# Expert-key scoring: query normalisation moved into centred keys and a scaled score copy, with a reordered start of the plan

A Trainium2 kernel in raw Bass, reviewed for correctness before it was run.

## The reference

~~~python
import math
import jax, jax.numpy as jnp
from jax import lax
import numpy as np
D_MODEL = 1024
BATCH = 1
SEQ = 512
DEPTH = 1
DEC_BATCH = 8
DEC_SEQ = 1
PAST_LEN = 4096
PAGE_SIZE = 128
PLE_DIM = 256
A_WIDTH = D_MODEL
A_GROUPS = 8
A_GROUP_DIM = A_WIDTH // A_GROUPS
A_CHUNK = 128
GLA_HEADS = 4
GLA_DK = D_MODEL // 2 // GLA_HEADS
GLA_DV = D_MODEL // GLA_HEADS
GLA_RANK = 16
GLA_TAU = 16.0
GLA_CHUNK = 16
PEER_HEADS = 8
PEER_NKEYS = 128
PEER_N = PEER_NKEYS * PEER_NKEYS
PEER_DKEY = 256
PEER_TOPK = 16
PEER_BLOCK = 128
DEEPNORM_ALPHA = (2.0 * DEPTH) ** 0.25
DEEPNORM_BETA = (8.0 * DEPTH) ** -0.25
LN_EPS = 1e-5
IN_SIZES = (A_WIDTH, A_WIDTH, GLA_HEADS * GLA_DK, GLA_HEADS * GLA_DK, GLA_HEADS * GLA_DV, GLA_HEADS * GLA_DV, GLA_RANK, D_MODEL, D_MODEL)
IN_COLS = sum(IN_SIZES)
kernel_name = 'hybrid_gmlp_gla_peer_decoder_step'
def _layernorm(x, g, b):
    xf = x.astype(jnp.float32)
    mu = jnp.mean(xf, axis=-1, keepdims=True)
    var = jnp.mean(jnp.square(xf - mu), axis=-1, keepdims=True)
    return ((xf - mu) * lax.rsqrt(var + LN_EPS) * g + b).astype(x.dtype)
def _chunk_spatial_gate(u, v, w_s, b_s):
    bsz, L, _ = v.shape
    c = min(L, A_CHUNK)
    n = L // c
    mask = jnp.tril(jnp.ones((c, c), dtype=bool))
    w = jnp.where(mask, w_s[:, :c, :c], 0)
    vc = v.reshape(bsz, n, c, A_GROUPS, A_GROUP_DIM)
    z = jnp.einsum('gts,bnsgd->bntgd', w, vc) + b_s[:, :c].T[:, :, None]
    return u * z.reshape(bsz, L, A_WIDTH)
def _gla_chunk(S, qkvg):
    q, k, v, g = qkvg
    c = q.shape[1]
    b = jnp.cumsum(g, axis=1)
    o_inter = jnp.einsum('bthk,bhkv->bthv', q * jnp.exp(b), S)
    mask = jnp.tril(jnp.ones((c, c), dtype=bool))[None, :, :, None, None]
    diff = b[:, :, None] - b[:, None, :]
    decay = jnp.where(mask, jnp.exp(jnp.minimum(diff, 0.0)), 0.0)
    att = jnp.einsum('bthk,bshk,btshk->bhts', q, k, decay)
    o = o_inter + jnp.einsum('bhts,bshv->bthv', att, v)
    b_last = b[:, -1]
    S_new = jnp.exp(b_last)[..., None] * S + jnp.einsum('bshk,bshv->bhkv', k * jnp.exp(b_last[:, None] - b), v)
    return S_new, o
def _gla(q, k, v, g, S0):
    bsz, L = q.shape[:2]
    c = math.gcd(L, GLA_CHUNK)
    n = L // c
    def to_chunks(t):
        return jnp.moveaxis(t.reshape(bsz, n, c, *t.shape[2:]), 1, 0)
    S_fin, o = lax.scan(_gla_chunk, S0, (to_chunks(q), to_chunks(k), to_chunks(v), to_chunks(g)))
    o = jnp.moveaxis(o, 0, 1).reshape(bsz, L, GLA_HEADS, GLA_DV)
    return o, S_fin
def _peer(x, w_q, keys, u_tab, v_tab):
    bsz, L, d = x.shape
    T = bsz * L
    blk = math.gcd(T, PEER_BLOCK)
    half = PEER_DKEY // 2
    keys_f = keys.astype(jnp.float32)
    def block(xb):
        q = (xb @ w_q).reshape(blk, PEER_HEADS, 2, half).astype(jnp.float32)
        mu = jnp.mean(q, axis=-1, keepdims=True)
        q = (q - mu) * lax.rsqrt(jnp.mean(jnp.square(q - mu), axis=-1, keepdims=True) + LN_EPS)
        s = jnp.einsum('thpd,hpnd->thpn', q, keys_f)
        s1, i1 = lax.top_k(s[:, :, 0], PEER_TOPK)
        s2, i2 = lax.top_k(s[:, :, 1], PEER_TOPK)
        cand = (s1[..., :, None] + s2[..., None, :]).reshape(blk, PEER_HEADS, PEER_TOPK * PEER_TOPK)
        sc, ci = lax.top_k(cand, PEER_TOPK)
        e1 = jnp.take_along_axis(i1, ci // PEER_TOPK, axis=-1)
        e2 = jnp.take_along_axis(i2, ci % PEER_TOPK, axis=-1)
        idx = e1 * PEER_NKEYS + e2
        gate = jax.nn.softmax(sc, axis=-1)
        h = jax.nn.gelu(jnp.einsum('thkd,td->thk', u_tab[idx], xb).astype(jnp.float32))
        w = (gate * h).astype(xb.dtype)
        return jnp.einsum('thk,thkd->td', w, v_tab[idx])
    y = lax.map(block, x.reshape(T // blk, blk, d))
    return y.reshape(bsz, L, d)
def _layer(x, p, S0, w_in, w_s, b_s, ln_v_g, ln_v_b, w_gk, b_gk, gla_norm_g, w_br_a, w_br_b, w_o,
           ln1_g, ln1_b, peer_wq, peer_keys, peer_u, peer_v, ln2_g, ln2_b, w_pe, w_pg):
    bsz, L, _ = x.shape
    proj = x @ w_in
    splits = np.cumsum(IN_SIZES)[:-1].tolist()
    ua, va, q, k, v, r, gk_low, g_a, g_b = jnp.split(proj, splits, axis=-1)
    va_n = _layernorm(jax.nn.gelu(va), ln_v_g, ln_v_b)
    y_a = _chunk_spatial_gate(jax.nn.gelu(ua), va_n, w_s, b_s)
    qf = q.reshape(bsz, L, GLA_HEADS, GLA_DK).astype(jnp.float32) * (GLA_DK ** -0.5)
    kf = k.reshape(bsz, L, GLA_HEADS, GLA_DK).astype(jnp.float32)
    vf = v.reshape(bsz, L, GLA_HEADS, GLA_DV).astype(jnp.float32)
    log_a = jax.nn.log_sigmoid((gk_low @ w_gk + b_gk).astype(jnp.float32)).reshape(bsz, L, GLA_HEADS, GLA_DK) / GLA_TAU
    o, S_new = _gla(qf, kf, vf, log_a, S0.astype(jnp.float32))
    o = o * lax.rsqrt(jnp.mean(jnp.square(o), axis=-1, keepdims=True) + LN_EPS) * gla_norm_g.astype(jnp.float32)
    y_b = jax.nn.silu(r) * o.reshape(bsz, L, GLA_HEADS * GLA_DV).astype(x.dtype)
    m = jax.nn.sigmoid(g_a) * (y_a @ w_br_a) + jax.nn.sigmoid(g_b) * (y_b @ w_br_b)
    x1 = _layernorm(DEEPNORM_ALPHA * x + m @ w_o, ln1_g, ln1_b)
    x2 = _layernorm(DEEPNORM_ALPHA * x1 + _peer(x1, peer_wq, peer_keys, peer_u, peer_v), ln2_g, ln2_b)
    x3 = x2 + (p @ w_pe) * jax.nn.sigmoid(x2 @ w_pg)
    c = min(L, A_CHUNK)
    return x3, S_new, va_n[:, L - c:]
def setup_inputs(seed: int = 0) -> dict:
    key = jax.random.key(seed)
    ks = jax.random.split(key, 32)
    def nrm(k, shape, scale):
        return jax.random.normal(k, shape, jnp.float32) * scale
    return {
        'x_prompt': nrm(ks[0], (BATCH, SEQ, D_MODEL), 1.0),
        'x_sample': nrm(ks[1], (DEC_BATCH, DEC_SEQ, D_MODEL), 1.0),
        'state_gla': nrm(ks[2], (DEPTH, DEC_BATCH, GLA_HEADS, GLA_DK, GLA_DV), 0.5),
        'p_prompt': nrm(ks[3], (DEPTH, BATCH, SEQ, PLE_DIM), 1.0),
        'p_sample': nrm(ks[4], (DEPTH, DEC_BATCH, DEC_SEQ, PLE_DIM), 1.0),
        'w_in': nrm(ks[5], (DEPTH, D_MODEL, IN_COLS), D_MODEL ** -0.5),
        'w_s': nrm(ks[6], (DEPTH, A_GROUPS, A_CHUNK, A_CHUNK), A_CHUNK ** -0.5),
        'b_s': 1.0 + nrm(ks[7], (DEPTH, A_GROUPS, A_CHUNK), 0.1),
        'ln_v_g': 1.0 + nrm(ks[8], (DEPTH, A_WIDTH), 0.05),
        'ln_v_b': nrm(ks[9], (DEPTH, A_WIDTH), 0.02),
        'w_gk': nrm(ks[10], (DEPTH, GLA_RANK, GLA_HEADS * GLA_DK), GLA_RANK ** -0.5),
        'b_gk': nrm(ks[11], (DEPTH, GLA_HEADS * GLA_DK), 0.1),
        'gla_norm_g': 1.0 + nrm(ks[12], (DEPTH, GLA_DV), 0.05),
        'w_br_a': nrm(ks[13], (DEPTH, A_WIDTH, D_MODEL), A_WIDTH ** -0.5),
        'w_br_b': nrm(ks[14], (DEPTH, GLA_HEADS * GLA_DV, D_MODEL), (GLA_HEADS * GLA_DV) ** -0.5),
        'w_o': nrm(ks[15], (DEPTH, D_MODEL, D_MODEL), DEEPNORM_BETA * D_MODEL ** -0.5),
        'ln1_g': 1.0 + nrm(ks[16], (DEPTH, D_MODEL), 0.05),
        'ln1_b': nrm(ks[17], (DEPTH, D_MODEL), 0.02),
        'peer_wq': nrm(ks[18], (DEPTH, D_MODEL, PEER_HEADS * PEER_DKEY), D_MODEL ** -0.5),
        'peer_keys': nrm(ks[19], (DEPTH, PEER_HEADS, 2, PEER_NKEYS, PEER_DKEY // 2), (PEER_DKEY // 2) ** -0.5),
        'peer_u': nrm(ks[20], (DEPTH, PEER_N, D_MODEL), D_MODEL ** -0.5),
        'peer_v': nrm(ks[21], (DEPTH, PEER_N, D_MODEL), DEEPNORM_BETA),
        'ln2_g': 1.0 + nrm(ks[22], (DEPTH, D_MODEL), 0.05),
        'ln2_b': nrm(ks[23], (DEPTH, D_MODEL), 0.02),
        'w_pe': nrm(ks[24], (DEPTH, PLE_DIM, D_MODEL), PLE_DIM ** -0.5),
        'w_pg': nrm(ks[25], (DEPTH, D_MODEL, D_MODEL), D_MODEL ** -0.5),
    }
def reference(x_prompt, x_sample, state_gla, p_prompt, p_sample, w_in, w_s, b_s, ln_v_g, ln_v_b, w_gk, b_gk,
              gla_norm_g, w_br_a, w_br_b, w_o, ln1_g, ln1_b, peer_wq, peer_keys, peer_u, peer_v, ln2_g, ln2_b,
              w_pe, w_pg):
    yp, ys = x_prompt, x_sample
    gla_p, gla_s, cv_p, cv_s = [], [], [], []
    for i in range(DEPTH):
        params = (w_in[i], w_s[i], b_s[i], ln_v_g[i], ln_v_b[i], w_gk[i], b_gk[i], gla_norm_g[i], w_br_a[i],
                  w_br_b[i], w_o[i], ln1_g[i], ln1_b[i], peer_wq[i], peer_keys[i], peer_u[i], peer_v[i],
                  ln2_g[i], ln2_b[i], w_pe[i], w_pg[i])
        s0_prompt = jnp.zeros((x_prompt.shape[0], GLA_HEADS, GLA_DK, GLA_DV), jnp.float32)
        yp, sp, vp = _layer(yp, p_prompt[i], s0_prompt, *params)
        ys, ss, vs = _layer(ys, p_sample[i], state_gla[i], *params)
        gla_p.append(sp)
        gla_s.append(ss)
        cv_p.append(vp)
        cv_s.append(vs)
    return (yp, ys, jnp.stack(gla_p), jnp.stack(gla_s), jnp.stack(cv_p), jnp.stack(cv_s))
_drawn_inputs = setup_inputs
def setup_inputs(seed=0):
    import zlib
    import numpy as np
    out = dict(_drawn_inputs(seed))
    spreads = {}
    factors = {'ln_v_b': 2.857, 'ln2_b': 3.224}
    for name, (base, spread) in spreads.items():
        noise = np.random.default_rng([zlib.crc32(name.encode()), seed]).standard_normal(out[name].shape)
        drawn = base * np.exp(spread * noise) if base else spread * noise
        out[name] = __import__('jax').numpy.asarray(drawn.astype(out[name].dtype))
    for name, factor in factors.items():
        out[name] = (out[name] * factor).astype(out[name].dtype)
    return out
~~~

## The kernel before

This version passed the check below.

Parts that the change does not touch are left out, as marked.

~~~python
import math
from contextlib import ExitStack
import concourse.bass as bass
from concourse import mybir
F32 = mybir.dt.float32
U32 = mybir.dt.uint32
ALU = mybir.AluOpType
ACT = mybir.ActivationFunctionType
AX = mybir.AxisListType
D = 1024
T, S = 512, 8
N = T + S
NT = T // 128
KC = D // 128
G = 8
H, DK, DV, RANK = 4, 128, 256, 16
PH, NK, TOPK = 8, 128, 16
SLOTS = PH * TOPK
EPS = 1e-5
ALPHA = 2.0 ** 0.25
TAU = 16.0
NEG = -3.0e38
BC = 256
BLOCKS = [f"{name}{i}" for name, width in (("q", H * DK), ("k", H * DK), ("v", D), ("va", D), ("ua", D), ("r", D),
                                           ("ga", D), ("gb", D), ("bra", D), ("brb", D)) for i in range(width // BC)]
TILES = ((0, 1), (2, 3, NT))
NG = (256, 256 + S)
CW = 256 + S
RING = 4
ROUTE_PARTS = 7
AHEAD = 4
ITERS = NT * PH
UB, VB = 6, 8
LAG = 4
LATE, END = 15, ITERS - 1
FIRST_SUMS = {(1, 3): 0, (1, 6): 4, (1, 10): 8, (1, 15): 12}
FIRST_V = {divmod(k - 3, TOPK): k for k in range(VB)} | {(1, k + 1): k for k in range(VB, 12)} | {(1, k + 2): k for k in (12, 13)} | {
    (2, k - 14): k for k in (14, 15)}
X2_OF_FIRST = 2 * PH
PAIR = 2 * TOPK
LAST_PAIR = ITERS // 2 - 1
PARTS, PT, PC = 4, 32, 256
SAMPLE_ROUTES_AT = 19
SAMPLE_DOTS_AT, SAMPLE_SUMS_AT = 26, 28
REST_AT = {0: 18, 1: 20, 2: 27, NT: 30}
# ... lines 46 to 109 left out
def cost(e):
# ... lines 111 to 115 left out
    return 1.0
def spread_over(events, first, last):
    table, total, run = {}, sum(cost(e) for e in events), 0.0
    start = first[0] * TOPK + first[1]
# ... lines 120 to 124 left out
    return table
def turn(g, name, j):
    return [("job", g, name, half, j) for half in range(2)]
def rest(j):
# ... lines 129 to 132 left out
DENSE = [(2, 6), (NT, 0), (2, 7), (NT, 1), (3, 0), (3, 1), (3, 2)]
# ... lines 134 to 164 left out
        at = {0: 0, 2: 1, 3: 2}
        if i in at:
            out += finish_part(c - 1)[at[i]:at[i] + (2 if i == 3 else 1)]
    return out
def plan():
    x1 = [[("x1", j, part) for part in range(2)] for j in range(NT + 1)]
    wo = [[("job", 0, "wo", i, j) for i in range(4)] for j in TILES[0]]
    wq = [("job", 0, "wq", i, j) for j in TILES[0] for i in range(PH)]
    first, second = choice(0, 0), choice(0, 1)
    out = mixers(0) + wo[0] + x1[0] + wo[1][:2] + turn(0, "t1", 0) + wq[:1] + first[:2] + wq[1:2] + first[2:4]
    out += second[:2] + first[4:5] + second[2:3] + first[5:] + second[3:4] + wo[1][2:3] + second[4:5]
    out += wo[1][3:] + wq[2:3] + second[5:6]
    close = out_rows(1) + [e for j in TILES[1] for e in x1[j]]
    close += [e for j in TILES[1] for e in turn(1, "t1", j)]
    wq2 = queries(1)
    behind = spread_over(wq[3:PH] + turn(0, "t1", 1) + wq[PH:] + mixers(1) + close + wq2[:1], (-1, 0), (13, 6))
    behind.update(spread_over(wq2[1:], (13, 10), (15, 15)))
    behind.setdefault((END, 10), []).append(("order", NT - 1))
    for k, e in enumerate(spread_norm("norm2")):
        behind[LATE, 2 + 2 * k] = behind.get((LATE, 2 + 2 * k), []) + [e]
# ... lines 185 to 239 left out
PLAN = plan()
JOB = {e: n for n, e in enumerate(e for e in PLAN if e[0] == "job")}
ON_DVE = ("kv", "ot", "outer", "brb", "z", "bra", "wo", "pe", "row", "ssum")
ACT_DONE = {e: n + 1 for n, e in enumerate(e for e in JOB if e[2] not in ON_DVE)}
DVE_DONE = {e: n + 1 for n, e in enumerate(e for e in JOB if e[2] in ON_DVE)}
JOB_AT = list(JOB)
BANKS = 3
FIRST = 32 - S
HELD_BLOCKS = [("wo", i, half) for i in range(2) for half in range(2)] + [("wq", 0, 0), ("wq", 0, 1), ("wq", 1, 0), ("wq", 3, 1)]
HELD_FROM = {("job", 0, "va", i, 1): i for i in range(4)}
# ... lines 250 to 257 left out
STREAM = stream_of(0) + stream_of(1)
AT = {b: s for s, b in enumerate(STREAM)}
HELD = {b: n for n, b in enumerate(HELD_BLOCKS)}
def last_job(b):
    return max(n for e, n in JOB.items() if e[1:3] == b[:2] and e[3] // (2 if b[1] in ("wo", "wq") else 1) == b[2])
def numbers(keys):
    return {k: n for n, k in enumerate(keys)}
ROUTE = numbers(e[1:3] for e in PLAN if e[0] == "route" and e[3] == 0)
LN = numbers(e[:2] for e in PLAN if e[0] in ("vln", "x1", "x2") and e[2] == 0)
X2 = numbers(e[1] for e in PLAN if e[0] == "x2" and e[2] == 0)
REST = numbers(e[1] for e in PLAN if e[0] == "order")
PT_IN = {j: 16 * (REST[j] + 1) for j in REST}
U_SAMPLE, V_SAMPLE = (SAMPLE_DOTS_AT + 1) * TOPK, (SAMPLE_SUMS_AT - 1) * TOPK
# ... lines 271 to 289 left out
U_LATE, V_LATE, V_END = u_number(LATE + 1, 0), v_number(LATE - 1, 0), v_number(END - 1, 4)
EARLY_FROM, EARLY_TO = u_number(1, 3), u_number(5, 0)
EARLY = [UB + 2, UB + 3]
U_PLACE = places(UB, u_number(ITERS - 1, TOPK - 1) + 1, {EARLY_FROM: EARLY, U_LATE: [UB, UB + 1]},
                 {slot: EARLY_TO for slot in EARLY})
U_LAST = sorted((m, slot) for slot, m in {p[0]: m for m, p in enumerate(U_PLACE)}.items() if slot not in EARLY)
V_PLACE = places(VB, v_number(ITERS - 1, TOPK - 1) + 1,
# ... lines 297 to 299 left out
def decoder_step(nc, x_all, x_t, state, p_t, w_blk, w_gkl, w_gk, b_gk, ws_t, ws0, b_s, lnv_g, lnv_b, gn_g,
                 w_o, ln1_g, ln1_b, w_q, keys_t, u_tab, v_tab, ln2_g, ln2_b, w_pe, w_pg,
                 y_all, st_p, st_s, cv_p, cv_s):
    with ExitStack() as ctx:
        def sem(name):
            return ctx.enter_context(nc.semaphore(name))
        def tensor(name, shape, dt=F32):
            return ctx.enter_context(nc.sbuf_tensor(name, shape, dt))
        WORDS = 51944
# ... lines 309 to 324 left out
        TW = KC * CW
        O_RING = room(RING * 2048)
# ... lines 327 to 331 left out
        O_LNA = room(2 * D)
        lna_g, lna_b = at(O_LNA, D), at(O_LNA + D, D)
        ln2g, ln2b = lna_g, lna_b
        O_WS = place[0]
# ... lines 336 to 342 left out
        O_HELD = place[0] - 4 * 2048
        held_wide = [at(O_HELD + 2048 * i, KC // 2, 512) for i in range(4)]
        assert 4 * 2048 <= VB * D
        O_PAD = place[0]
        wpadV = [take(PAIR, 32) for _ in range(2)]
        Q = [take(PH, 256) for _ in range(2)]
# ... lines 349 to 352 left out
        O_X, O_QK, O_R = room(TW), room(TW), room(TW)
# ... lines 354 to 356 left out
        O_L = room(2592)
# ... lines 358 to 372 left out
        idxS, gatesS = at(O_L + 1024, 2, TOPK, dtype=U32), at(O_L + 1056, 2, TOPK)
        idxT, gateT = at(O_L + 1088, PAIR, dtype=U32), at(O_L + 1120, PAIR)
        wpad = at(O_L + 1280, S, S)
        hS, aS = (at(O_L + 1344 + S * i, S) for i in range(2))
        qS = at(O_L + 1392, 2, 256)
        vbuf.append(at(O_WS, D))
        ubuf += [at(O_WS + D + D * i, D) for i in range(2)]
        vbuf += ubuf
        ubuf += [at(O_LNA + D * i, D) for i in range(2)]
        z_bias = Q[1].rearrange("p a b -> p (a b)")[:, 0:G * 128].rearrange("p (a b) -> p a b", a=G)
        hS2 = at(O_L + 1376, 2, S)
        same_row = mask
        y_base = Q[0].rearrange("p a b -> p (a b)")[:, 0:D]
        part_stats, quarter = aP[:, 0:24].rearrange("p (a b) -> p a b", a=PARTS), aP[:, 32:32 + PARTS]
        x2Tp = x2T.rearrange("p a b -> p (a b)")
        def piece(c):
            return slice(PC * c, PC * c + PC)
        def block(i):
            return slice(PT * i, PT * i + PT)
        def values(j):
            return x1[:, 2 + j % 2, :] if j < NT else x1[:, NT, :]
        def q_of(j, h):
            return Q[j % 2][:, h, :] if j < NT else qS[:, h, :]
        ident = tensor("ident", [128, 128])
# ... lines 397 to 421 left out
        Y = ctx.enter_context(nc.psum_tensor("Y", [128, 2, 512], F32))
        PJ = ctx.enter_context(nc.psum_tensor("PJ", [128, BANKS, 512], F32))
        R = ctx.enter_context(nc.psum_tensor("R", [128, 512], F32))
        Z = [Y[:, c % 2, 0:PC] for c in range(PARTS)]
        XD = ctx.enter_context(nc.psum_tensor("XD", [128, 1024], F32))
# ... lines 427 to 430 left out
        lnv_in, ln1_in, ln2_in, keys_in = (sem(n) for n in ("lnv_in", "ln1_in", "ln2_in", "keys_in"))
        xr_in = [sem(f"xr_in{j}") for j in range(NT + 1)]
        wpg_in, wpe_in, pt_in, pt_ok = sem("wpg_in"), sem("wpe_in"), sem("pt_in"), sem("pt_ok")
        s0_in, s0_out = [sem(f"s0_in{i}") for i in range(2)], [sem(f"s0_out{i}") for i in range(2)]
        const_ok, cst_v, pool_chain, act_chain, dve_chain = (sem(n) for n in (
            "const_ok", "cst_v", "pool_chain", "act_chain", "dve_chain"))
        pj_done, pj_act, pj_dve = sem("pj_done"), sem("pj_act"), sem("pj_dve")
        soft_part, mid_ok, fac_ok, ent_ok, e_ok, qk_ok = (sem(n) for n in (
            "soft_part", "mid_ok", "fac_ok", "ent_ok", "e_ok", "qk_ok"))
        clear_ok = sem("clear_ok")
        att_ok, s_ok, ms_ok, sdo_ok, on_ok, kpad_ok, qpad_ok, s0_new = (sem(n) for n in (
            "att_ok", "s_ok", "ms_ok", "sdo_ok", "on_ok", "kpad_ok", "qpad_ok", "s0_new"))
        var_ok, sd_ok, vn_ok, m_ok, x1_ok, x2_ok = (sem(n) for n in ("var_ok", "sd_ok", "vn_ok", "m_ok", "x1_ok", "x2_ok"))
        varr_ok, sdr_ok, nmr_ok, qn_ok, qt_done, qt_ok, s_done, sc_ok, exp_in, exp_ok, route_ok, idxv_ok = (sem(n) for n in (
            "varr_ok", "sdr_ok", "nmr_ok", "qn_ok", "qt_done", "qt_ok", "s_done", "sc_ok", "exp_in", "exp_ok", "route_ok", "idxv_ok"))
        u_in = [sem(f"u_in{i}") for i in range(len(ubuf))]
        v_in = [sem(f"v_in{i}") for i in range(len(vbuf))]
        u_used, v_used, h_ok, g_ok, w_ok, wpv_ok, ap_ok, y_done, y_read = (sem(n) for n in (
            "u_used", "v_used", "h_ok", "g_ok", "w_ok", "wpv_ok", "ap_ok", "y_done", "y_read"))
        hs_ok, gs_ok, wpad_ok, ids_ok = (sem(n) for n in ("hs_ok", "gs_ok", "wpad_ok", "ids_ok"))
        base_ok, masks_ok, compact_ok, z_done, pst_ok, mixed, pvar_ok, psd_ok, px2_ok = (sem(n) for n in (
            "base_ok", "masks_ok", "compact_ok", "z_done", "pst_ok", "mixed", "pvar_ok", "psd_ok", "px2_ok"))
        rows_out = sem("rows_out")
        x3_ok, em_ok, cv_out, stp_out, y_out = (sem(n) for n in ("x3_ok", "em_ok", "cv_out", "stp_out", "y_out"))
# ... lines 455 to 458 left out
        def _(sp):
# ... lines 460 to 496 left out
            for j in range(2):
                sp.dma_start(x1[:, j, :], x_all[cols(j), :]).then_inc(xr_in[j], 16)
            sp.dma_start(keysT, keys_t).then_inc(keys_in, 16)
            both = {}
            for s, b in enumerate(STREAM):
                both.setdefault(last_job(b), []).append(s)
            for e in PLAN:
                if e in HELD_FROM:
# ... lines 505 to 508 left out
                    src = (w_o if name == "wo" else w_q)[i]
                    sp.dma_start(held_wide[m], src[:, 4 * half:4 * half + 4, :]).then_inc(held_in[m], 16)
                if e[0] == "job":
                    for s in both.get(JOB[e], []):
# ... lines 513 to 580 left out
        def _(pool):
# ... lines 582 to 600 left out
            def gather_v(m, rows_of):
# ... lines 602 to 604 left out
                elif slot > VB:
                    pool.wait_ge(u_used, dict((s, u) for u, s in U_LAST)[slot - VB - 1] + 1)
                pool.indirect_dma_start(vbuf[slot], None, v_tab, bass.IndirectOffsetOnAxis(rows_of, 0)).then_inc(
                    v_in[slot], 16)
            for n in range(-1, ITERS + 2):
                if n == 1:
                    pool.wait_ge(pj_done, JOB["job", 0, "wq", 1, 1] + 1)
                    for pad in wpadV:
                        pool.memset(pad, 0.0).then_inc(clear_ok, 1)
                if n + 1 < ITERS:
                    pool.wait_ge(route_ok, ROUTE[divmod(n + 1, PH)] + 1)
                if n == SAMPLE_DOTS_AT:
                    pool.wait_ge(ids_ok, 2)
# ... lines 618 to 620 left out
                for k in range(TOPK if n <= ITERS else LAG):
# ... lines 622 to 629 left out
                    if (m, i) == (0, 0):
                        pool.wait_ge(pj_done, JOB["job", 0, "wo", 3, 1] + 1)
                    if i == 0:
                        pool.wait_ge(idxv_ok, m // 2 + 1)
                    if m == SAMPLE_SUMS_AT - 1 and i % 8 == 0:
                        for b in range(i // 2, i // 2 + 4):
# ... lines 636 to 645 left out
        def _(act):
# ... lines 647 to 651 left out
            def evacuate(e):
# ... lines 653 to 656 left out
                if name == "low":
                    act.activation(gkl[:, 0:ng], src[0:RANK, 0:ng], ACT.Copy).then_inc(pj_act, 1)
                elif name == "decay":
                    act.activation(logT[:, i, 0:ng], src[:, 0:ng], ACT.Identity, bias=bgk[:, i:i + 1]).then_inc(pj_act, 1)
                elif name in ("q", "k"):
                    act.activation(qkT[:, (0 if name == "q" else H) + 2 * i + c, 0:ng], src[:, 0:ng], ACT.Copy,
                                   scale=DK ** -0.5 if name == "q" else 1.0).then_inc(pj_act, 1)
                elif name == "r":
                    if (i, c) == (0, 0):
# ... lines 666 to 673 left out
                elif name == "v":
                    p = rows(c)
                    act.activation(values(c)[0:p, BC * i:BC * i + BC], src[0:p, 0:BC], ACT.Copy).then_inc(pj_act, 1)
                elif name == "va":
                    p = rows(c)
# ... lines 679 to 681 left out
                elif name == "wq":
                    p = rows(c)
                    if c == NT:
                        act.wait_ge(x1_ok, NT + 1)
                        b = slice(i % 4 * 32, i % 4 * 32 + 32)
                        act.activation(qS[b, i // 4, :], src[b, 0:256], ACT.Copy).then_inc(pj_act, 1)
                        return
                    if g:
                        act.wait_ge(qt_done, ROUTE[c - 2, PH - 1] + 1)
                    act.activation(q_of(c, i), src[:, 0:256], ACT.Copy).then_inc(pj_act, 1)
                elif name == "att":
                    act.wait_ge(att_ok, 2 * c + i + 1)
                    act.activation(knat, src[:, 256:512].rearrange("p (a b) -> p a b", a=2), ACT.Copy).then_inc(pj_act, 1)
                elif name == "o":
                    act.wait_ge(qk_ok, 2 * g + 2)
                    head_outputs(c, 2 * i, 2, 128, src)
                elif name == "sk":
                    act.activation(knatS, src[0:S, :].rearrange("p (a b) -> p a b", a=H), ACT.Copy).then_inc(pj_act, 1)
                elif name == "os":
                    head_outputs(NT, i, 1, S, src)
                elif name in ("normv", "norm1", "norm2"):
                    dst = (lna_g, lna_b)[i][:, 512 * c:512 * c + 512]
                    act.activation(dst, src, ACT.Copy).then_inc(pj_act, 1)
                elif name in ("t1", "t2"):
                    p = rows(c)
                    dst = x1T[:, 4 * i:4 * i + 4, local(c)] if name == "t1" else x2T[:, 4 * i:4 * i + 4, 0:p]
                    act.activation(dst, src.rearrange("p (a b) -> p a b", a=4)[:, :, 0:p], ACT.Copy).then_inc(pj_act, 1)
                elif name == "part turn":
                    act.activation(x2Tp[:, piece(i)], src[:, 0:PC], ACT.Copy).then_inc(pj_act, 1)
                elif name == "part gate":
                    act.wait_ge(x3_ok, 4 * REST[NT - 1])
# ... lines 713 to 717 left out
            def soft_logs(g):
                act.wait_ge(pj_act, ACT_DONE["job", g, "decay", H - 1])
                tmp, src = rT[:, 0:H, 0:NG[g]], logT[:, :, 0:NG[g]]
                link(act.activation(tmp, src, ACT.Abs))
                link(act.activation(tmp, tmp, ACT.Exp, scale=-1.0))
                act.activation(tmp, tmp, ACT.Ln, bias=1.0).then_inc(soft_part, 1)
            def decays(j):
                g = group(j)
                if j == TILES[g][0]:
                    act.wait_ge(mid_ok, g + 1)
                    f = slice(2 * g, 2 * g + 2 + g)
                    act.activation(fac[:, f, :], fac[:, f, :], ACT.Exp, scale=1.0 / TAU).then_inc(fac_ok, 1)
                if j == NT:
                    act.activation(egT[:, :, :], logT[:, :, 256:CW], ACT.Exp, scale=1.0 / TAU).then_inc(e_ok, 1)
                    return
                if j % 2:
# ... lines 734 to 739 left out
                last.then_inc(e_ok, 1)
            def head_outputs(j, first, n, p, src):
                for i in range(n):
                    last = act.activation(oN[j % 2][0:p, first + i, :], src[0:p, i * DV:(i + 1) * DV], ACT.Square,
                                          accum_out=ss[0:p, j % 2, first + i:first + i + 1])
                link(last)
                act.activation(oN[j % 2][0:p, first:first + n, :], src[0:p, 0:n * DV].rearrange("p (a b) -> p a b", a=n),
                               ACT.Copy).then_inc(pj_act, 1)
            def route(j, h, part):
                r, q = ROUTE[j, h], q_of(j, h)
                if part == 0:
                    act.wait_ge(varr_ok, r + 1)
                    act.activation(sdR[:, :], mvR[:, :, 1:2].rearrange("p a b -> p (a b)"), ACT.Sqrt).then_inc(sdr_ok, 1)
                elif part == 1:
                    act.wait_ge(nmr_ok, r + 1)
                    for i in range(2):
                        half = q[:, 128 * i:128 * i + 128]
                        act.activation(half, half, ACT.Identity, scale=rsR[:, i:i + 1],
                                       bias=mvR[:, i, 0:1]).then_inc(qn_ok, 1)
                elif part == 5:
                    act.wait_ge(exp_in, r + 1)
                    act.activation(ex[:, :], top[:, :], ACT.Exp, bias=soft[:, 0:1],
                                   accum_out=soft[:, 1:2]).then_inc(exp_ok, 1)
            def turned(j, h):
                r = ROUTE[j, h]
                act.wait_ge(qt_done, r + 1)
                act.activation(qT, R[:, 0:256].rearrange("p (a b) -> p a b", a=2), ACT.Copy).then_inc(qt_ok, 1)
            def take_scores(j, h):
                r = ROUTE[j, h]
                act.wait_ge(s_done, r + 1)
                if r:
                    act.wait_ge(route_ok, r)
                act.activation(scores, R[:, 256:512].rearrange("p (a b) -> p a b", a=2), ACT.Copy).then_inc(sc_ok, 1)
            def spread(m):
                act.wait_ge(w_ok, m + 1)
                if m >= 2:
                    act.wait_ge(v_used, v_number(2 * m - 3, TOPK - 1) + 1)
                act.wait_ge(clear_ok, 2)
                for j in range(4):
                    b = slice(32 * j, 32 * j + 32)
                    dst = wpadV[m % 2].rearrange("p a b -> p (a b)").rearrange("p (c x) -> p c x", c=4)
                    last = act.activation(dst[b, :, 8 * j:8 * j + 33 * 7 + 1:33],
# ... lines 782 to 794 left out
            def order(j):
# ... lines 796 to 799 left out
                if j == NT:
                    act.activation(pT[:, :, 0:p], p_read[:, :, 0:p], ACT.Copy).then_inc(pt_ok, 1)
                    return
                for c in range(2):
# ... lines 804 to 854 left out
        def _(v):
            chain = [0]
            def count(ins):
                chain[0] += 1
                ins.then_inc(dve_chain, 1)
            def link(ins):
                count(ins)
                v.wait_ge(dve_chain, chain[0])
            v.wait_ge(const_ok, 5)
            v.tensor_scalar(aP.rearrange("p (c j i) -> p c j i", c=4, j=4),
                            ident[:, :].rearrange("p (j c i) -> p c j i", c=4, j=4), ALPHA, None, ALU.mult).then_inc(ap_ok, 1)
            def constants():
                v.wait_ge(ws_in, 16)
                v.wait_ge(row_in, 48)
                v.tensor_tensor(wsT, wsT, mask.unsqueeze(1).broadcast_to([128, G, 128]), ALU.mult).then_inc(cst_v, 1)
                v.tensor_copy(bs0[:, :, :], bsrow.rearrange("p (a b) -> p a b", a=G)[:, :, 0:1].broadcast_to(
                    [1, G, S])).then_inc(cst_v, 1)
                v.tensor_tensor(dg[:, :, :], ident[0:S, 0:S].unsqueeze(1).broadcast_to([S, G, S]),
                                w00[:, :].unsqueeze(2).broadcast_to([S, G, S]), ALU.mult).then_inc(cst_v, 1)
            def scan(g):
                v.wait_ge(soft_part, g + 1)
# ... lines 876 to 896 left out
            def decayed(j):
# ... lines 898 to 900 left out
                if j == TILES[1][0]:
# ... lines 902 to 905 left out
                    v.sem_inc(ent_ok, 1)
                v.wait_ge(pj_act, ACT_DONE["job", g, "k", 1, 1])
                v.wait_ge(e_ok, j + 1)
                count(v.tensor_tensor(qkT[:, 0:H, local(j)], qkT[:, 0:H, local(j)], Ep, ALU.mult))
                link(v.tensor_tensor(qkT[:, H:2 * H, local(j)], qkT[:, H:2 * H, local(j)], Em, ALU.mult))
                v.sem_inc(qk_ok, 1)
            def output_norm(j):
                p = rows(j)
                v.wait_ge(pj_act, ACT_DONE["job", group(j), "o", 1, j] if j < NT else ACT_DONE["job", 1, "os", H - 1, NT])
                v.tensor_scalar(ss[0:p, j % 2, :], ss[0:p, j % 2, :], 1.0 / DV, EPS, ALU.mult, ALU.add).then_inc(ms_ok, 1)
                v.wait_ge(sdo_ok, j + 1)
                link(v.reciprocal(ss[0:p, j % 2, :], sdO[0:p, :]))
                v.tensor_tensor(oN[j % 2][0:p], oN[j % 2][0:p], ss[0:p, j % 2, :].unsqueeze(2).broadcast_to([p, H, DV]),
                                ALU.mult).then_inc(on_ok, 1)
            def sample_head(h):
                v.wait_ge(pj_act, ACT_DONE["job", 1, "sk", 0, NT])
                v.wait_ge(e_ok, NT + 1)
                if h:
                    v.wait_ge(pj_done, JOB["job", 1, "outer", h - 1, 3] + 1)
                v.tensor_tensor(kpad, knatS[:, h, :].unsqueeze(1).broadcast_to([S, S, 128]),
                                ident[0:S, 0:S].unsqueeze(2).broadcast_to([S, S, 128]), ALU.mult).then_inc(kpad_ok, 1)
            def sample_query(h):
                if h:
                    v.wait_ge(pj_done, JOB["job", 1, "os", h - 1, NT] + 1)
                v.tensor_copy(qpad[:, :, :].rearrange("p a b -> p (a b)")[:, 0:S * S:S + 1],
                              qkT[:, h, 256:CW]).then_inc(qpad_ok, 1)
            def layernorm(what, j, part):
                p, i = rows(j), int(what == "x2")
                t = values(j)[0:p] if what == "vln" else x1[0:p, j, :]
                if part == 0:
                    if what == "vln":
                        v.wait_ge(pj_act, ACT_DONE["job", group(j), "va", 3, j])
                    elif what == "x1":
                        v.wait_ge(pj_dve, DVE_DONE["job", group(j), "wo", 3, j])
                    elif j == NT:
                        v.wait_ge(pj_dve, DVE_DONE["job", 1, "ssum", 1, 1])
# ... lines 942 to 945 left out
                    link(v.bn_aggr(mv[i][0:p, :], bn[i][0:p].rearrange("p a b -> p (a b)")))
                    v.tensor_scalar(mv[i][0:p, 1:2], mv[i][0:p, 1:2], EPS, None, ALU.add).then_inc(var_ok, 1)
                    return
                loaded, n, gain, shift, done = {
# ... lines 950 to 954 left out
                if what == "x2" or group(j):
                    name = {"vln": "normv", "x1": "norm1", "x2": "norm2"}[what]
                    v.wait_ge(pj_act, ACT_DONE["job", 1, name, 1, 1])
                else:
                    v.wait_ge(loaded, n)
# ... lines 960 to 998 left out
            def combine(e):
# ... lines 1000 to 1020 left out
                if name == "ot":
                    p = rows(c)
                    v.wait_ge(pj_act, ACT_DONE["job", g, "r", 3, 1])
                    t = src.rearrange("p (a b) -> p a b", a=4)
                    for q in range(2):
# ... lines 1026 to 1045 left out
                if name == "z":
                    p = rows(c)
                    v.wait_ge(pj_act, ACT_DONE["job", g, "ua", 3, 1])
                    t = uaT[:, 4 * i:4 * i + 4, local(c)]
                    z = src[:, 0:4 * p].rearrange("p (a b) -> p a b", a=4)
# ... lines 1051 to 1056 left out
                if name == "row":
# ... lines 1058 to 1066 left out
                    if (i, c) == (S - 1, 1):
                        v.tensor_tensor(hS, hS2[:, 0, :], hS2[:, 1, :], ALU.add).then_inc(hs_ok, 1)
                    return
                if name == "ssum":
# ... lines 1071 to 1073 left out
                    v.scalar_tensor_tensor(out=t, in0=t, scalar=1.0 if c else ALPHA, in1=src[0:S, :], op0=ALU.mult,
                                           op1=ALU.add).then_inc(pj_dve, 1)
                    return
                if name == "brb":
                    v.wait_ge(pj_act, ACT_DONE["job", g, "gb", i, c])
                    t = gbT[:, 2 * i + c, 0:NG[g]]
                    v.tensor_tensor(t, t, src[:, 0:NG[g]], ALU.mult).then_inc(pj_dve, 1)
                elif name == "bra":
                    v.wait_ge(pj_act, ACT_DONE["job", g, "ga", i, c])
                    t, b = gaT[:, 2 * i + c, 0:NG[g]], gbT[:, 2 * i + c, 0:NG[g]]
                    v.tensor_tensor(t, t, src[:, 0:NG[g]], ALU.mult).then_inc(pj_dve, 1)
                    v.wait_ge(pj_dve, n)
                    v.tensor_tensor(t, t, b, ALU.add).then_inc(m_ok, 1)
                elif name == "wo":
                    p = rows(c)
                    v.wait_ge(xr_in[c], 16)
                    t = x1[0:p, c, 256 * i:256 * i + 256]
                    v.scalar_tensor_tensor(out=t, in0=t, scalar=ALPHA, in1=src[0:p, 0:256], op0=ALU.mult,
                                           op1=ALU.add).then_inc(pj_dve, 1)
                else:
                    p = rows(c)
                    v.wait_ge(pj_act, ACT_DONE["job", g, "pg", i, c])
                    s, t = sg[0:p, 256 * i:256 * i + 256], x1[0:p, c, 256 * i:256 * i + 256]
                    v.tensor_tensor(s, s, src[0:p, 0:256], ALU.mult).then_inc(pj_dve, 1)
                    v.wait_ge(pj_dve, n)
                    v.tensor_tensor(t, t, s, ALU.add).then_inc(x3_ok, 1)
            def top16(vals16, inds16, src):
                link(v.max(vals16[:, 0:8], src))
                link(v.max_index(inds16[:, 0:8], vals16[:, 0:8], src))
                link(v.match_replace(src, vals16[:, 0:8], src, NEG))
                link(v.max(vals16[:, 8:16], src))
                link(v.max_index(inds16[:, 8:16], vals16[:, 8:16], src))
            def route(j, h, part):
                p, r, q = 128, ROUTE[j, h], q_of(j, h)
                if part == 0:
                    if r:
                        v.wait_ge(qn_ok, 2 * r)
                    last = h if j < NT else 4 * h + 3
                    v.wait_ge(pj_act, ACT_DONE["job", group(j), "wq", last, j])
                    count(v.bn_stats(bnR[0:p, 0, :], q[0:p, 0:128]))
                    link(v.bn_stats(bnR[0:p, 1, :], q[0:p, 128:256]))
                    count(v.bn_aggr(mvR[0:p, 0, :], bnR[0:p, 0, :]))
                    link(v.bn_aggr(mvR[0:p, 1, :], bnR[0:p, 1, :]))
                    v.tensor_scalar(mvR[0:p, :, 1:2], mvR[0:p, :, 1:2], EPS, None, ALU.add).then_inc(varr_ok, 1)
                elif part == 1:
                    v.wait_ge(sdr_ok, r + 1)
                    link(v.reciprocal(rsR[0:p, :], sdR[0:p, :]))
                    mean = mvR[:, :, 0:1].rearrange("p a b -> p (a b)")
                    v.scalar_tensor_tensor(out=mean, in0=mean, scalar=-1.0, in1=rsR[:, :], op0=ALU.mult,
                                           op1=ALU.mult).then_inc(nmr_ok, 1)
                elif part == 2:
                    v.wait_ge(sc_ok, r + 1)
                    top16(vals[0:p, 0, :], inds[0:p, 0, :], scores[0:p, 0, :])
                elif part == 3:
                    top16(vals[0:p, 1, :], inds[0:p, 1, :], scores[0:p, 1, :])
                    v.tensor_copy(indf[0:p], inds[0:p])
                elif part == 4:
                    link(v.tensor_tensor(cand[0:p].rearrange("p (a b) -> p a b", a=TOPK),
                                         vals[0:p, 0, :].unsqueeze(2).broadcast_to([p, TOPK, TOPK]),
# ... lines 1133 to 1146 left out
                else:
                    v.wait_ge(exp_ok, r + 1)
                    link(v.reciprocal(soft[0:p, 2:3], soft[0:p, 1:2]))
                    m = (j * PH + h) % AHEAD
# ... lines 1151 to 1161 left out
            def dot(n, k):
                m = u_number(n, k)
                if n % PH == 0 and k == 0:
                    v.wait_ge(x1_ok, n // PH + 1)
                    link(v.tensor_copy(XD[:, :], x1[:, n // PH, :]))
                slot, before, _ = U_PLACE[m]
                v.wait_ge(u_in[slot], 16 * (before + 1))
                t = ubuf[slot]
                v.tensor_tensor_reduce(out=t, in0=t, in1=XD[:, :], scale=1.0, scalar=0.0, op0=ALU.mult,
                                       op1=ALU.add, accum_out=hraw[:, n % 2, k:k + 1]).then_inc(u_used, 1)
                if k == TOPK - 1:
                    v.wait_ge(u_used, m + 1)
# ... lines 1174 to 1182 left out
            for e in PLAN:
# ... lines 1184 to 1207 left out
                elif what == "gate":
                    q = piece(args[0])
                    v.wait_ge(em_ok, 1)
                    v.wait_ge(pj_act, ACT_DONE["job", 1, "part gate", args[0]])
                    link(v.tensor_tensor(sg[:, q], sg[:, q], XD[:, q], ALU.mult))
                    v.tensor_tensor(x1[:, NT - 1, q], x1[:, NT - 1, q], sg[:, q], ALU.add).then_inc(x3_ok, 1)
                elif what == "masks":
                    masks()
# ... lines 1216 to 1242 left out
        def _(pe):
# ... lines 1244 to 1251 left out
            def job(e):
# ... lines 1253 to 1305 left out
                elif name == "part gate":
                    pe.wait_ge(pj_act, ACT_DONE["job", 1, "part turn", i])
                    for k in range(KC):
                        chunk = PC * i + 128 * (k % 2) + PT * (k // 2)
# ... lines 1310 to 1326 left out
                elif name == "o":
                    pe.wait_ge(att_ok, 2 * c + i + 1)
                    pe.wait_ge(pj_act, ACT_DONE["job", g, "v", 3, c])
                    if c:
                        pe.wait_ge(s_ok, 2 * (c - 1) + i + 1)
# ... lines 1332 to 1339 left out
                elif name == "kv":
                    pe.wait_ge(pj_act, ACT_DONE["job", g, "att", i, c])
                    for a in range(2):
                        h = 2 * i + a
# ... lines 1344 to 1382 left out
                    p = rows(c)
                    if name == "t1":
                        pe.wait_ge(x1_ok, c + 1)
                    else:
                        pe.wait_ge(x2_ok, 2 * X2[c] + i + 1)
                    for a in range(4):
                        k = 4 * i + a
                        last = nc.tensor.transpose(out[:, a * 128:a * 128 + p], x1[0:p, c, k * 128:(k + 1) * 128],
                                                   ident[0:p, 0:p])
                elif name == "row":
                    pe.wait_ge(x1_ok, NT + 1)
                    last = mm(out, ident[0:S, i:i + 1].broadcast_to([S, 128]), x1[0:S, NT, 512 * c:512 * c + 512], start=True,
                              stop=True)
                elif name == "ssum":
                    pe.wait_ge(wpad_ok, 1)
                    for b in range(4 * c, 4 * c + 4):
                        m = v_sample(b)
                        slot, before, _ = V_PLACE[m]
                        pe.wait_ge(v_in[slot], 16 * (before + 1))
# ... lines 1402 to 1410 left out
                    for k in range(KC):
                        last = mm(out[:, 0:ng], w[:, k, 128 * c:128 * c + 128], src[:, k, 0:ng], start=k == 0,
                                  stop=k == KC - 1)
                last.then_inc(pj_done, 1)
                if name == "ssum" and i:
                    pe.wait_ge(pj_done, n + 1)
                    pe.sem_inc(v_used, 4)
            def turn_queries(j, h):
                r, q = ROUTE[j, h], q_of(j, h)
                pe.wait_ge(qn_ok, 2 * r + 2)
                if r:
                    pe.wait_ge(sc_ok, r)
                for i in range(2):
                    last = nc.tensor.transpose(R[:, i * 128:i * 128 + 128], q[:, 128 * i:128 * i + 128], ident[:, :])
                last.then_inc(qt_done, 1)
            def make_scores(j, h):
                r = ROUTE[j, h]
                pe.wait_ge(qt_ok, r + 1)
                pe.wait_ge(keys_in, 16)
                for i in range(2):
                    out = R[:, 256 + i * 128:384 + i * 128]
                    if j < NT:
                        last = mm(out, qT[:, i, :], keysT[:, 2 * h + i, :], start=True, stop=True)
                        continue
                    for a in range(4):
                        b = slice(32 * a, 32 * a + 32)
                        last = mm(out[b], qT[:, i, b], keysT[:, 2 * (4 * h + a) + i, :], start=True, stop=True)
                last.then_inc(s_done, 1)
            def sums(n, k):
                d = n * TOPK + k
# ... lines 1441 to 1497 left out
            for e in PLAN:
# ... lines 1499 to 1509 left out
                elif what == "mix":
                    pe.wait_ge(masks_ok, 1)
                    pe.wait_ge(pst_ok, args[0] + 1)
                    mm(R[:, 0:6 * PARTS], same_row, part_stats, start=True, stop=True).then_inc(mixed, 1)
                elif what == "sums":
                    sums(*args)
def kernel(**inputs):
# ... lines 1517 to 1564 left out
    for name, t in ins.items():
        arrays[f"in_{name}"] = np.ascontiguousarray(t)
        aps.append(nc.dram_tensor(f"in_{name}", t.shape, F32, kind="ExternalInput").ap())
    for name, shape in outs.items():
        aps.append(nc.dram_tensor(f"out_{name}", shape, F32, kind="ExternalOutput").ap())
# ... lines 1570 to 1577 left out
~~~

## The change

The routing step normalised each query half (subtract the mean, multiply by the reciprocal deviation) before transposing it and scoring it against the keys. The change uses linearity. The keys are centred once along the key dimension by four matmuls with I − 1/128, and the reciprocal deviation is applied per token when the scores are copied out of PSUM. Raw queries can then be transposed as soon as they are projected, so the statistics chain leaves the path to the first scores, and two ScalarE passes and one VectorE operation per route disappear. The start of the plan is reordered to use this.

~~~diff
--- before.py
+++ after.py
@@ -170,10 +170,11 @@
     x1 = [[("x1", j, part) for part in range(2)] for j in range(NT + 1)]
     wo = [[("job", 0, "wo", i, j) for i in range(4)] for j in TILES[0]]
     wq = [("job", 0, "wq", i, j) for j in TILES[0] for i in range(PH)]
     first, second = choice(0, 0), choice(0, 1)
-    out = mixers(0) + wo[0] + x1[0] + wo[1][:2] + turn(0, "t1", 0) + wq[:1] + first[:2] + wq[1:2] + first[2:4]
-    out += second[:2] + first[4:5] + second[2:3] + first[5:] + second[3:4] + wo[1][2:3] + second[4:5]
+    keys = [("job", 0, "keys", i) for i in range(4)]
+    out = mixers(0) + wo[0] + keys + x1[0] + wo[1][:1] + turn(0, "t1", 0) + wq[:1] + first[2:3] + first[:2] + first[3:4] + wq[1:2]
+    out += second[:2] + first[4:5] + second[2:3] + first[5:] + second[3:4] + wo[1][1:3] + second[4:5]
     out += wo[1][3:] + wq[2:3] + second[5:6]
     close = out_rows(1) + [e for j in TILES[1] for e in x1[j]]
     close += [e for j in TILES[1] for e in turn(1, "t1", j)]
     wq2 = queries(1)
@@ -378,8 +379,9 @@
         vbuf.append(at(O_WS, D))
         ubuf += [at(O_WS + D + D * i, D) for i in range(2)]
         vbuf += ubuf
         ubuf += [at(O_LNA + D * i, D) for i in range(2)]
+        center = Q[0][:, PH - 1, 0:128]
         z_bias = Q[1].rearrange("p a b -> p (a b)")[:, 0:G * 128].rearrange("p (a b) -> p a b", a=G)
         hS2 = at(O_L + 1376, 2, S)
         same_row = mask
         y_base = Q[0].rearrange("p a b -> p (a b)")[:, 0:D]
@@ -436,14 +438,15 @@
             "const_ok", "cst_v", "pool_chain", "act_chain", "dve_chain"))
         pj_done, pj_act, pj_dve = sem("pj_done"), sem("pj_act"), sem("pj_dve")
         soft_part, mid_ok, fac_ok, ent_ok, e_ok, qk_ok = (sem(n) for n in (
             "soft_part", "mid_ok", "fac_ok", "ent_ok", "e_ok", "qk_ok"))
+        center_ok = sem("center_ok")
         clear_ok = sem("clear_ok")
         att_ok, s_ok, ms_ok, sdo_ok, on_ok, kpad_ok, qpad_ok, s0_new = (sem(n) for n in (
             "att_ok", "s_ok", "ms_ok", "sdo_ok", "on_ok", "kpad_ok", "qpad_ok", "s0_new"))
         var_ok, sd_ok, vn_ok, m_ok, x1_ok, x2_ok = (sem(n) for n in ("var_ok", "sd_ok", "vn_ok", "m_ok", "x1_ok", "x2_ok"))
-        varr_ok, sdr_ok, nmr_ok, qn_ok, qt_done, qt_ok, s_done, sc_ok, exp_in, exp_ok, route_ok, idxv_ok = (sem(n) for n in (
-            "varr_ok", "sdr_ok", "nmr_ok", "qn_ok", "qt_done", "qt_ok", "s_done", "sc_ok", "exp_in", "exp_ok", "route_ok", "idxv_ok"))
+        varr_ok, sdr_ok, rsr_ok, qt_done, qt_ok, s_done, sc_ok, exp_in, exp_ok, route_ok, idxv_ok = (sem(n) for n in (
+            "varr_ok", "sdr_ok", "rsr_ok", "qt_done", "qt_ok", "s_done", "sc_ok", "exp_in", "exp_ok", "route_ok", "idxv_ok"))
         u_in = [sem(f"u_in{i}") for i in range(len(ubuf))]
         v_in = [sem(f"v_in{i}") for i in range(len(vbuf))]
         u_used, v_used, h_ok, g_ok, w_ok, wpv_ok, ap_ok, y_done, y_read = (sem(n) for n in (
             "u_used", "v_used", "h_ok", "g_ok", "w_ok", "wpv_ok", "ap_ok", "y_done", "y_read"))
@@ -698,8 +701,11 @@
                 elif name == "sk":
                     act.activation(knatS, src[0:S, :].rearrange("p (a b) -> p a b", a=H), ACT.Copy).then_inc(pj_act, 1)
                 elif name == "os":
                     head_outputs(NT, i, 1, S, src)
+                elif name == "keys":
+                    act.activation(keysT[:, 4 * i:4 * i + 4, :], src.rearrange("p (a b) -> p a b", a=4), ACT.Copy).then_inc(
+                        pj_act, 1)
                 elif name in ("normv", "norm1", "norm2"):
                     dst = (lna_g, lna_b)[i][:, 512 * c:512 * c + 512]
                     act.activation(dst, src, ACT.Copy).then_inc(pj_act, 1)
                 elif name in ("t1", "t2"):
@@ -745,18 +751,12 @@
                 link(last)
                 act.activation(oN[j % 2][0:p, first:first + n, :], src[0:p, 0:n * DV].rearrange("p (a b) -> p a b", a=n),
                                ACT.Copy).then_inc(pj_act, 1)
             def route(j, h, part):
-                r, q = ROUTE[j, h], q_of(j, h)
+                r = ROUTE[j, h]
                 if part == 0:
                     act.wait_ge(varr_ok, r + 1)
                     act.activation(sdR[:, :], mvR[:, :, 1:2].rearrange("p a b -> p (a b)"), ACT.Sqrt).then_inc(sdr_ok, 1)
-                elif part == 1:
-                    act.wait_ge(nmr_ok, r + 1)
-                    for i in range(2):
-                        half = q[:, 128 * i:128 * i + 128]
-                        act.activation(half, half, ACT.Identity, scale=rsR[:, i:i + 1],
-                                       bias=mvR[:, i, 0:1]).then_inc(qn_ok, 1)
                 elif part == 5:
                     act.wait_ge(exp_in, r + 1)
                     act.activation(ex[:, :], top[:, :], ACT.Exp, bias=soft[:, 0:1],
                                    accum_out=soft[:, 1:2]).then_inc(exp_ok, 1)
@@ -768,9 +768,12 @@
                 r = ROUTE[j, h]
                 act.wait_ge(s_done, r + 1)
                 if r:
                     act.wait_ge(route_ok, r)
-                act.activation(scores, R[:, 256:512].rearrange("p (a b) -> p a b", a=2), ACT.Copy).then_inc(sc_ok, 1)
+                act.wait_ge(rsr_ok, r + 1)
+                for i in range(2):
+                    last = act.activation(scores[:, i, :], R[:, 256 + 128 * i:384 + 128 * i], ACT.Copy, scale=rsR[:, i:i + 1])
+                last.then_inc(sc_ok, 1)
             def spread(m):
                 act.wait_ge(w_ok, m + 1)
                 if m >= 2:
                     act.wait_ge(v_used, v_number(2 * m - 3, TOPK - 1) + 1)
@@ -862,8 +865,9 @@
                 v.wait_ge(dve_chain, chain[0])
             v.wait_ge(const_ok, 5)
             v.tensor_scalar(aP.rearrange("p (c j i) -> p c j i", c=4, j=4),
                             ident[:, :].rearrange("p (j c i) -> p c j i", c=4, j=4), ALPHA, None, ALU.mult).then_inc(ap_ok, 1)
+            v.tensor_scalar(center, ident[:, :], -1.0 / 128, None, ALU.add).then_inc(center_ok, 1)
             def constants():
                 v.wait_ge(ws_in, 16)
                 v.wait_ge(row_in, 48)
                 v.tensor_tensor(wsT, wsT, mask.unsqueeze(1).broadcast_to([128, G, 128]), ALU.mult).then_inc(cst_v, 1)
@@ -1105,10 +1109,8 @@
                 link(v.max_index(inds16[:, 8:16], vals16[:, 8:16], src))
             def route(j, h, part):
                 p, r, q = 128, ROUTE[j, h], q_of(j, h)
                 if part == 0:
-                    if r:
-                        v.wait_ge(qn_ok, 2 * r)
                     last = h if j < NT else 4 * h + 3
                     v.wait_ge(pj_act, ACT_DONE["job", group(j), "wq", last, j])
                     count(v.bn_stats(bnR[0:p, 0, :], q[0:p, 0:128]))
                     link(v.bn_stats(bnR[0:p, 1, :], q[0:p, 128:256]))
@@ -1116,12 +1118,11 @@
                     link(v.bn_aggr(mvR[0:p, 1, :], bnR[0:p, 1, :]))
                     v.tensor_scalar(mvR[0:p, :, 1:2], mvR[0:p, :, 1:2], EPS, None, ALU.add).then_inc(varr_ok, 1)
                 elif part == 1:
                     v.wait_ge(sdr_ok, r + 1)
-                    link(v.reciprocal(rsR[0:p, :], sdR[0:p, :]))
-                    mean = mvR[:, :, 0:1].rearrange("p a b -> p (a b)")
-                    v.scalar_tensor_tensor(out=mean, in0=mean, scalar=-1.0, in1=rsR[:, :], op0=ALU.mult,
-                                           op1=ALU.mult).then_inc(nmr_ok, 1)
+                    if r:
+                        v.wait_ge(sc_ok, r)
+                    v.reciprocal(rsR[0:p, :], sdR[0:p, :]).then_inc(rsr_ok, 1)
                 elif part == 2:
                     v.wait_ge(sc_ok, r + 1)
                     top16(vals[0:p, 0, :], inds[0:p, 0, :], scores[0:p, 0, :])
                 elif part == 3:
@@ -1388,8 +1389,12 @@
                     for a in range(4):
                         k = 4 * i + a
                         last = nc.tensor.transpose(out[:, a * 128:a * 128 + p], x1[0:p, c, k * 128:(k + 1) * 128],
                                                    ident[0:p, 0:p])
+                elif name == "keys":
+                    pe.wait_ge(keys_in, 16)
+                    pe.wait_ge(center_ok, 1)
+                    last = mm(out, center, keysT[:, 4 * i:4 * i + 4, :], start=True, stop=True)
                 elif name == "row":
                     pe.wait_ge(x1_ok, NT + 1)
                     last = mm(out, ident[0:S, i:i + 1].broadcast_to([S, 128]), x1[0:S, NT, 512 * c:512 * c + 512], start=True,
                               stop=True)
@@ -1416,18 +1421,18 @@
                     pe.wait_ge(pj_done, n + 1)
                     pe.sem_inc(v_used, 4)
             def turn_queries(j, h):
                 r, q = ROUTE[j, h], q_of(j, h)
-                pe.wait_ge(qn_ok, 2 * r + 2)
+                pe.wait_ge(pj_act, ACT_DONE["job", group(j), "wq", h if j < NT else 4 * h + 3, j])
                 if r:
                     pe.wait_ge(sc_ok, r)
                 for i in range(2):
                     last = nc.tensor.transpose(R[:, i * 128:i * 128 + 128], q[:, 128 * i:128 * i + 128], ident[:, :])
                 last.then_inc(qt_done, 1)
             def make_scores(j, h):
                 r = ROUTE[j, h]
                 pe.wait_ge(qt_ok, r + 1)
-                pe.wait_ge(keys_in, 16)
+                pe.wait_ge(pj_act, ACT_DONE["job", 0, "keys", h // 2 if j < NT else 2 * h + 1])
                 for i in range(2):
                     out = R[:, 256 + i * 128:384 + i * 128]
                     if j < NT:
                         last = mm(out, qT[:, i, :], keysT[:, 2 * h + i, :], start=True, stop=True)
~~~

## The check

The check is the build for the chip, then a run in the instruction-level simulator with its race detector on. The run must end, and the outputs must be finite and agree with the reference within bounds. The ways it can end:

A. it passes
B. a data race: two accesses to the same memory (SBUF, PSUM or DRAM) that nothing orders, a PSUM bank conflict among them
C. a semaphore race: a wait that different increments can meet, or an increment or clear that is not ordered with a wait and can change what the wait sees
D. deadlock or hang: instructions wait on each other for ever, whether the build finds the cycle, the simulator stops, or the run times out
E. NaN or inf turns up in an output or on the way
F. wrong values: finite, but they differ from the reference by more than the check allows
G. a read of memory that was never written or still holds another tile's data, or an access out of bounds
H. the build refuses the kernel: no space, an operand or instruction that the hardware rules do not allow, or a check of the builder such as low-precision accumulation
I. the chip stops the program with an error

## The review, before the run

**Algebra.** Sum over d of (q−mu)·rs·key equals rs · q · (I − 11ᵀ/128)·key. `center` is `ident` plus −1/128, is symmetric, and both of its values are exact in fp32. `mm(out, center, keysT[:, 4 * i:4 * i + 4, :])` contracts over partitions, which are d. Its output is 512 fp32 columns, one bank. A 3-D moving operand into a 2-D output already occurs with `part_stats`. Score partitions are tokens, so `scale=rsR[:, i:i+1]` is the right axis, also for the sample blocks of 32 partitions. Rounding stays at fp32 level, so the top-16 choice is about as exposed to near ties as before.

**keysT in place.** PE waits `keys_in` and `center_ok`. ACT writes back after `pj_done`, and the blocks are disjoint. Head h uses planes 2h and 2h+1, which is block h//2. Sample half h uses planes 8h..8h+7, whose last block is 2h+1. Both match the new `pj_act` wait.

**center in Q[0] head 7.** DVE writes all 128×128 values at the start. ACT overwrites the place only at `wq` 7 of tile 0, after its evacuation of keys 3 has waited for PE. The visible aliases are `y_base` (words 0–1023, late) and `z_bias` (in Q[1]); words 1792–1919 are clear of both. An early tenant in left-out lines would break this.

**rsR, sdR, mvR.**
- The reciprocal waits `sc_ok` r, so the previous score copies have read `rsR`. Only the second copy increments, which relies on in-order completion as `head_outputs` already does.
- `take_scores` waits `rsr_ok` r+1. There is one increment per route on each semaphore.
- The dropped `qn_ok` wait protected `mvR`. Its only ACT reader now is the Sqrt, which DVE has already awaited through `sdr_ok` in part 1.
- `sdR` is rewritten after ACT itself has waited for the reciprocal in `take_scores`.

**Q reuse.** `qt_done` no longer implies that `bn_stats` has read q. The overwrite by `wq` of tile c waits on `qt_done`. ACT ran the Sqrt of that earlier route first, and it waits on `varr_ok`, which follows the linked statistics. The old `qn_ok` chain forced that ACT order, and the later plan is unchanged, so the overwrite is still ordered.

**PSUM bank R.** Transposes wait `sc_ok` r and scores wait `qt_ok`. ACT reads between those points, so PE and ACT do not meet. The keys jobs take the normal three-bank rotation.

**Deadlock.** The risky edit is `first[2:3] + first[:2] + first[3:4]`. If index 2 held `take_scores`, ACT would wait for `rsr_ok` before its own Sqrt and hang. The old plan rules that out. `second[2:3]` stood before `first[5:]`, and `take_scores` of the second route needs `route_ok` 1, which needs the exp in `first[5:]`. Index 2 is therefore the query turn.

In the new order, ACT runs the `wq` 0 copy, the turned copy, the Sqrt and then the score copy. DVE runs the statistics, then the reciprocal. `second[:2]` comes after the first scores, so its `sc_ok` 1 wait can be met. Later routes need part 1 of r behind the scores of r−1, which a sequential plan gives, but those lines are not shown.

**Moved wo jobs.** `wo` (1,1) now follows `wq` 1. The group-0 `wo` weights are held in the V buffers, and the first V gather waits for `wo` (3,1), which is still last. Job counters are recomputed from PLAN.

**Build.** Four-element jobs exist already (`decay`, `part gate`). The semaphore count is unchanged: two removed, two added. `ACT.Copy` with a per-partition scale is newly visible here; the Trainium skill's "ScalarE: Activation LUTs" allows pointer operands for scale. No name removed by the diff appears in the shown code.

Least trust: `center` living in Q[0], together with the new `sc_ok` wait in part 1 against the unseen part of the plan.

A 0.83, B 0.05, C 0.01, D 0.04, E 0.01, F 0.03, G 0.01, H 0.02, I 0.00

Forecast: A.

## The result

The version passed the check. It also gave the right result on a Trainium2 chip.

## Which parts matter

Each of these was run through the same check:

- the change without its part at lines 772 to 866 (from `act.activation(scores, R[:, 256:512].rearrange("p (a b) -> p a b", a=2`) of the kernel before: deadlocked ("DeadlockException: Deadlock detected! / simulate(): machine quiescent with 22 timeline(s) still parked — deadlock: /   core 0 I-11362: parked on DeviceAcquire { device: Engine { engine: PE, component: WAIT_STAGE }, role: OTHER, parts: DeviceParts { mask: 65535, mode: 0 } }")

## Why

**Keys centred once.** The score of a normalised query half is rs · (q − mu) · key, and that equals rs · q · ((I − 11ᵀ/128) · key). `center` holds `ident` plus -1/128 and is symmetric, so the `lhsT.T @ rhs` form needs no transpose. The contraction runs over the partitions of `keysT`, which is the key dimension. Four jobs of four planes each cover all sixteen planes, and each output is 512 fp32 columns, one bank.

**The increment behind `center`.** PE comes to the keys jobs after `wo[0]` and stops at `pe.wait_ge(center_ok, 1)`. The only increment is on the vector line `v.tensor_scalar(center, ident[:, :], -1.0 / 128, None, ALU.add).then_inc(center_ok, 1)`, which stands before the vector engine's plan loop and depends only on `const_ok`.

The run with a part left out bears on this. Its range, lines 772 to 866 of the kernel before, holds both the new score copy and this vector line. Without them it deadlocked. By the code, PE then waits on a semaphore that nothing raises. The message, an instruction parked on PE's `WAIT_STAGE`, agrees with that but does not name the semaphore.

**In-place write of `keysT`.** PE reads the planes of a job and raises `pj_done`. ScalarE then copies the result over the same planes. Scores wait for the right block: head h uses planes 2h and 2h+1, which is job h // 2. Sample half h uses planes 8h to 8h+7, whose last job is 2h+1. The old wait on `keys_in` alone says nothing about the write-back. In this plan, though, the four keys jobs stand before every `wq` job, and the query turn of each route already waits on `pj_act` for its `wq` job, so PE has passed the keys counts before the scores. The new wait states that dependence directly instead of leaving it to the plan order (not removed in a run).

**`center` inside `Q[0]`.** The place is head 7 of tile 0. ScalarE overwrites it with the `wq` 7 copy, which comes after the keys evacuations on the same engine, and those follow PE's reads. An earlier use of that place that nothing ordered with these accesses would have been a race (not run).

**`rsR` across routes.** ScalarE reads it in the score copy of route r−1. The vector engine rewrites it for route r only after `v.wait_ge(sc_ok, r)`. There is one increment of `sc_ok` per route, so value r means that copies 0 to r−1 are done. Without that wait `sdr_ok` would still cover the read where the Sqrt of route r follows the copy of route r−1 on ScalarE; the lines that settle this for every route are not shown (not run). The `link` on the reciprocal could go because no vector instruction shown reads `rsR` any more, ScalarE reads it behind `act.wait_ge(rsr_ok, r + 1)`, and the next route's reciprocal, which writes `rsR` again, stands behind `v.wait_ge(sc_ok, r)`, raised by a copy that had itself waited for `rsr_ok`.

**Statistics without `qn_ok`.** The old wait kept `mvR` from being rewritten while ScalarE read it for the bias. That read is gone. The remaining one, the Sqrt, is awaited through `sdr_ok` in part 1.

**Order of the first route.** In the new plan `first[2:3]` comes before `first[:2]`. This works only if that event does not need the statistics. The query turn now waits on `pj_act` and `sc_ok`, so raw queries can go first. Had the score copy been moved there, ScalarE would have waited for `rsr_ok` ahead of its own Sqrt and hung (not run).

**What is not settled.** The one left-out run removes two things together, so it does not test the per-token scale or the `rsr_ok` wait alone. The waits on `sc_ok` and the `keys` jobs were not removed singly. The plain pass, with the race detector on, shows that they suffice together in that run, not that each is needed.

## On a chip

The chip result is shown and is right, but it does not say how often the program was run or under what timing. Only the second score copy raises `sc_ok`; the Trainium skill's "PSUM — Partial Sum Buffer" gives the ScalarE queue as strict FIFO. The code relies on more: that the first copy is complete when the second one is, which that statement about the queue does not spell out.

## The review in hindsight

The forecast was right, and no real flaw shows. The step that decided it was the work on the reordered plan. The review asked what would happen if index 2 were the score copy. It ruled this out from the old plan: `second[2:3]` stood before `first[5:]`, and a second score copy there would have waited for `route_ok` before the first route's own exp. That left the query turn as the event moved ahead of the statistics, which the new waits allow.

It also counted `sc_ok` against the new wait in part 1, and matched key blocks to heads for both the prompt and the sample routes. It noted that PE waits on `center_ok`, and that the vector engine fills `center` at the start. The run with that line and the new score copy left out deadlocked, which fits that dependence. Its doubt was placed on `center` in `Q[0]` and on `sc_ok`; both held.

## What to carry to other kernels

When a normalisation is moved from the data to the weights and the output copy, list every wait that the removed steps used to imply, and find for each buffer what orders its rewrite now. A new semaphore with a single increment should be traced to that increment and to what the increment itself waits for: here the run without the part that holds it deadlocked. Where a buffer becomes the scale of a copy, check what orders the producer of the next trip after that copy; here it is the wait on `sc_ok`.
